# A change to a kernel

A Trainium2 kernel in raw Bass. Each change is traced through the code before it is run; then its result is given, and at the end why.

## The inputs

From the reference program:

~~~python
D_MODEL = 2048
BATCH = 1
SEQ = 256
DEPTH = 1
D_MIX = D_MODEL
D_LRU = D_MIX // 2
D_RWKV = D_MIX - D_LRU
LRU_HEADS = 8
LRU_HEAD_DIM = D_LRU // LRU_HEADS
CONV_WIDTH = 4
LRU_C = 8.0
RWKV_HEAD_DIM = 64
RWKV_HEADS = D_RWKV // RWKV_HEAD_DIM
DECAY_LORA = 64
AAA_LORA = 64
GATE_LORA = 160
RWKV_COLS = 3 * D_RWKV + DECAY_LORA + AAA_LORA + GATE_LORA
IN_COLS = 2 * D_LRU + RWKV_COLS
PEER_HEADS = 8
PEER_NKEYS = 128
PEER_EXPERTS = PEER_NKEYS * PEER_NKEYS
PEER_DQ = 256
PEER_DHALF = PEER_DQ // 2
PEER_TOPK = 16
PEER_BLOCK = 128
NORM_EPS = 1e-6
GN_EPS = 64e-5
kernel_name = "hybrid_rglru_rwkv7_peer"
~~~

The reference program's inputs, by name, type and shape:

~~~text
x: float32 [1, 256, 2048]
norm1_g: float32 [1, 2048]
w_in: float32 [1, 2048, 5408]
conv_w: float32 [1, 4, 1024]
conv_b: float32 [1, 1024]
lru_wa: float32 [1, 8, 128, 128]
lru_ba: float32 [1, 1024]
lru_wi: float32 [1, 8, 128, 128]
lru_bi: float32 [1, 1024]
lru_lambda: float32 [1, 1024]
rwkv_mu: float32 [1, 3360]
rwkv_w0: float32 [1, 1024]
rwkv_w2: float32 [1, 64, 1024]
rwkv_a0: float32 [1, 1024]
rwkv_a2: float32 [1, 64, 1024]
rwkv_g2: float32 [1, 160, 1024]
rwkv_k_k: float32 [1, 1024]
rwkv_k_a: float32 [1, 1024]
rwkv_r_k: float32 [1, 16, 64]
rwkv_lnx_w: float32 [1, 1024]
rwkv_lnx_b: float32 [1, 1024]
w_out: float32 [1, 2048, 2048]
norm2_g: float32 [1, 2048]
peer_wq: float32 [1, 2048, 2048]
peer_keys: float32 [1, 8, 2, 128, 128]
peer_u: float32 [1, 16384, 2048]
peer_v: float32 [1, 16384, 2048]
normf_g: float32 [2048]
~~~

## The kernel

This version passes the check below. Parts that the changes do not touch are left out, as marked.

~~~python
from contextlib import ExitStack
import numpy as np
import concourse.bass as bass
from concourse import mybir
F32 = mybir.dt.float32
F32R = mybir.dt.float32r
U32 = mybir.dt.uint32
BF16 = mybir.dt.bfloat16
ALU = mybir.AluOpType
ACT = mybir.ActivationFunctionType
AX_X = mybir.AxisListType.X
P = 128
SEQ = 256
NT2 = SEQ // P
D = 2048
KC = D // P
PIECE = 1024
D_LRU = 1024
CT = D_LRU // P
LORA_TILES = 3
GROUPS = 4
# ... lines 22 to 32 left out
for _name, _n in (("g1", KC), ("g2", KC), ("conv_w", 4 * CT), ("conv_b", CT), ("ba", CT), ("bi", CT),
                  ("lam", CT), ("mu", 27), ("w0", CT), ("a0", CT), ("k_k", CT), ("k_a", CT),
                  ("r_k", CT), ("lnw", CT), ("lnb", CT)):
# ... lines 36 to 38 left out
def w_in_order():
    def group(g):
        return [(kind, 2 * g + c) for kind in "rkv" for c in range(2)]
    lru = [(kind, c) for c in range(CT) for kind in ("xb", "gate")]
    order = [("lora", i) for i in range(LORA_TILES)] + group(0)
    for g in range(1, GROUPS):
        order += group(g) + lru[3 * (g - 1):3 * g]
    return order + lru[9:]
ORDER = w_in_order()
N_IN = len(ORDER)
N_OUT = KC
# ... lines 50 to 53 left out
T_OUT = N_IN
T_Q = T_OUT + N_OUT
# ... lines 56 to 65 left out
N_V_COLS = (PIECE, DD - PIECE)
# ... lines 67 to 73 left out
N_GATHER = 6
V_RAWS, V_HIS = 4, 3
V_FIRST, V_EVERY = 10, 6
N_ONEJ, N_ONEI, N_ONEG = 4, 10, 4
N_FIRST, N_CAST = 4, 4
# ... lines 79 to 84 stand in the diff
for _lv in range(1, 6):
    RWKV_JOBS += [f"y{_lv}_0", f"y{_lv}_1"] + (["m2_0", "m2_1"] if _lv == 1 else [])
    for _half in range(2):
        RWKV_JOBS += [f"{_kind}{_lv}_{_half}" for _kind in (("t", "tt") if _lv < 5 else ("tt",))]
CHUNK_BANKS = {"r0": 5, "r1": 6, "yc0": 7, "yc1": 2, "st": 3, "sa": 4}
# ... lines 90 to 92 left out
def psum_plan():
# ... lines 94 to 96 left out
    for g in range(GROUPS):
        for t in MARKS[g]:
            names.append(("tile", t, t % 2))
        for n, job in enumerate(RWKV_JOBS):
# ... lines 101 to 104 left out
    for c in range(CT):
        names.append(("lru", c, (2, 3, 6, 7)[c % 4]))
# ... lines 107 to 117 left out
    for name, i, bank in names:
# ... lines 119 to 121 left out
PLAN = psum_plan()
def full_counts():
    counts, out = [0] * 8, {}
    for (name, i), (bank, _) in PLAN.items():
# ... lines 126 to 130 left out
def hybrid_layer_kernel(nc, a, out):
    ctx = ExitStack()
    with ctx:
        sems = {}
        def sem(name):
            if name not in sems:
                sems[name] = ctx.enter_context(nc.semaphore(name))
            return sems[name]
# ... lines 139 to 157 left out
        scal = place("scal", [P, 64])
# ... lines 159 to 169 left out
        def ar(name, first, shape, dt=F32):
            assert first + int(np.prod(shape[1:])) * (2 if dt == BF16 else 4) // 4 <= ARENA_F, name
            return at(name, shape, dt, ARENA + 4 * first)
# ... lines 173 to 187 left out
        wai = nx("wai", [P, 2, CT, P])
        xc = nx("xc", [P, CT, SEQ])
        gate = nx("gate", [P, CT, SEQ])
        yR_hi = nx("yR_hi", [P, CT, SEQ], F32R)
        yR_lo = nx("yR_lo", [P, CT, SEQ], F32R)
        rkv = [nx(f"rkv{i}", [P, 3, 2, SEQ]) for i in range(2)]
        lora = nx("lora", [P, 3, SEQ])
        group_at = f[0]
# ... lines 196 to 222 left out
        Rm = ar("Rm", group_at, [P, 4, 64])
        SA = ar("SA", group_at + 256, [P, NT2, 4, 64])
        ST = [ar("ST0", group_at + 768, [P, 2, 64]), ST1]
        y_tm = ar("y_tm", inv_at, [P, NT2, 2, P])
        yT = ar("yT", inv_at + 512, [P, 2, SEQ])
        ysq = ar("ysq", ym_at, [P, 4, 64])
        x_sb = ar("x_sb", group_at, [P, NT2, D])
# ... lines 230 to 239 stand in the diff
        TK = TOPK_TILE * SEQ
        qT = [ar(f"qT{i}", TK + i * SEQ, [P, SEQ]) for i in range(2)]
        tk_s = ar("tk_s", TK + 512, [P, P])
        tk_cand = ar("tk_cand", TK + 640, [P, TOPK, TOPK])
        tk_cand2 = ar("tk_cand2", TK + 896, [P, TOPK * TOPK])
# ... lines 245 to 264 left out
        oneG = [at(f"oneG{i}", [P, TOK4, P], F32, raw_at + o)
                for i, o in enumerate((51200, 53248, 69632, 71680))]
# ... lines 267 to 280 left out
        assert 4 * DD * V_RAWS + 1024 <= 24576 and 24576 + 4 * DD * V_HIS <= 43008
        assert 59392 + 4 * DS * 3 >= 65536 + 768 and 59392 + 4 * DS * N_GATHER <= 73728
# ... lines 283 to 315 left out
        full = [sem(f"bank_full{i}") for i in range(8)]
# ... lines 317 to 326 left out
        hw0, ha0, hba, hbi, nsp = (scal[:, 6 + 8 * i:14 + 8 * i] for i in range(5))
        eps_c, gneps_c, ssq8 = scal[:, 46:47], scal[:, 47:48], scal[:, 48:56]
        p_number, minus_p, one_c = (scal[:, 56 + i:57 + i] for i in range(3))
# ... lines 330 to 332 left out
        def bank(name, i):
            return ps[:, PLAN[name, i][0]]
        def freed(name, i):
            return free[PLAN[name, i][0]]
        def wait_full(eng, name, i):
            b, n = PLAN[name, i]
            if name == "tile":
                eng.wait_ge(mm_done, 2 * i + 2)
            else:
                eng.wait_ge(full[b], FULLS[name, i])
        def wait_free(eng, name, i):
            b, n = PLAN[name, i]
            if n:
                eng.wait_ge(free[b], n)
        def wait_read(eng, name, i):
            b, n = PLAN[name, i]
# ... lines 349 to 353 left out
        LRU_HALF = (range(CT // 2), range(CT // 2, CT))
        def lru_part(x, h):
            return x[:, CT // 2 * h:CT // 2 * (h + 1), :]
        def dest(t):
# ... lines 358 to 360 left out
            return rkv[(c // 2) % 2][:, "rkv".index(kind), c % 2]
        @block.sync
        def _(sync):
            xv = a["x"].rearrange("o (t p) d -> p (o t) d", p=P)
            for t in range(NT2):
                for q in range(2):
                    part = slice(PIECE * q, PIECE * q + PIECE)
# ... lines 368 to 370 left out
                    sync.dma_start(cols[:, :], a["cols"]).then_inc(sem("cols_in"), 16)
            def load(n, src):
                if n >= NR:
                    sync.wait_ge(mm_done, n - NR + 1)
# ... lines 375 to 385 stand in the diff
            for t in range(N_U):
                for half in range(2):
                    load(2 * (T_U + t) + half, a["peer_u"][t, half])
            def load_v(k):
                i, half = k // 2, k % 2
                cols_v = slice(PIECE * half, PIECE * half + N_V_COLS[half])
# ... lines 392 to 443 left out
        def _(pool):
# ... lines 445 to 459 left out
            pool.dma_start(wai[:, 0], a["lru_wa"].rearrange("h i j -> i h j")).then_inc(
                sem("wai_in"), 16)
            pool.dma_start(wai[:, 1], a["lru_wi"].rearrange("h i j -> i h j")).then_inc(
                sem("wai_in"), 16)
            pool.dma_start(iota[:, :], a["consts"][:, P:2 * P]).then_inc(sem("iota_in"), 16)
            pool.wait_ge(sem("yR_lo"), GROUPS)
# ... lines 466 to 538 left out
        def _(act):
            def mark(ins, name, value):
                ins.then_inc(sem(name), 1)
                act.wait_ge(sem(name), value)
            def hi_piece(n, it=0, step=2 * NR):
# ... lines 544 to 546 left out
                nc.scalar.activation(hi[n % NR][:, :], raw[n % NR][:, :], ACT.Copy).then_inc(hi_done, 1)
            def norm_root(i):
                act.wait_ge(sem("ssq_done"), i)
                nc.scalar.activation(sd, ssq, ACT.Sqrt, scale=1.0 / D, bias=eps_c).then_inc(
# ... lines 551 to 567 left out
            for t in range(NT2):
# ... lines 569 to 573 left out
                nc.scalar.activation(sd[:, t:t + 1], ssq[:, t:t + 1], ACT.Sqrt, scale=1.0 / D,
                                     bias=eps_c).then_inc(sem("row_root"), 1)
# ... lines 576 to 579 left out
            def result(t):
                kind, c = ORDER[t]
                wait_full(act, "tile", t)
                pb = bank("tile", t)[:, 0:SEQ]
                if kind == "xb":
                    if c:
                        act.wait_ge(sem("conv_done"), c)
                    nc.scalar.activation(xpad[:, 3:3 + SEQ], pb, ACT.Copy).then_inc(freed("tile", t), 1)
                elif kind == "gate":
                    nc.scalar.activation(gate[:, c], pb, ACT.Gelu_apprx_tanh).then_inc(
                        freed("tile", t), 1)
                else:
                    q = SHIFTED.index(t)
                    if q >= 2:
                        wait_read(act, "tile", SHIFTED[q - 2])
                    nc.scalar.activation(mshift[q % 2][:, 1:1 + SEQ], pb, ACT.Copy,
                                         scale=col("mu", MU[t])).then_inc(sem("mu_done"), 1)
# ... lines 597 to 603 left out
            for t in range(9):
                tile(t)
                if t == 3:
                    wait_read(act, "tile", 2)
                    nc.scalar.activation(lora[0:64, 0], lora[0:64, 0], ACT.Tanh).then_inc(
                        sem("lora_act"), 1)
                    nc.scalar.activation(lora[:, 1:3], lora[:, 1:3], ACT.Tanh, scale=0.5).then_inc(
                        sem("lora_act"), 1)
                if t == 6:
                    act.wait_ge(sem("lam_abs"), 1)
                    nc.scalar.activation(sp[1], sp[0], ACT.Exp, scale=-1.0).then_inc(sem("lam_exp"), 1)
                    act.wait_ge(sem("lam_u"), 1)
                    nc.scalar.activation(sp[3], sp[2], ACT.Ln).then_inc(sem("lam_ln"), 1)
            for g in range(GROUPS):
                marks = list(MARKS[g])
# ... lines 619 to 621 left out
                for c in range(2):
                    if g == 0:
                        wait_read(act, "tile", ORDER.index(("k", c)))
                    ins = nc.scalar.activation(sq[:, c], rkv[g % 2][:, 1, c], ACT.Square,
                                               scale=col("k_k", 2 * g + c))
# ... lines 627 to 635 left out
                ins.then_inc(freed("zw", g), 1)
# ... lines 637 to 640 left out
                ins.then_inc(freed("za", g), 1)
                wait_read(act, "za", g)
                for c in range(2):
                    ins = nc.scalar.activation(k2[:, c], aT[:, c], ACT.Identity,
                                               scale=hka[:, 2 * g + c:2 * g + c + 1],
                                               bias=oka[:, 2 * g + c:2 * g + c + 1])
                ins.then_inc(sem("k2_factor"), 1)
                wait_full(act, "gate", g)
                nc.scalar.activation(gT[:, :, :].rearrange("p c t -> p (c t)"), bank("gate", g),
                                     ACT.Copy).then_inc(freed("gate", g), 1)
                if 1 in ROOM[g]:
                    his(marks[0])
                act.wait_ge(sem("scan_done"), g + 1)
                nc.scalar.activation(iP[:, :, :].rearrange("p c (k t) -> p (c k) t", t=CHUNK),
                                     P65[:, :, 1:65], ACT.Exp, scale=0.5 * EXPM).then_inc(
                    sem("ip_done"), 1)
                act.wait_ge(sem("ip_done"), g + 1)
                nc.scalar.activation(P65[:, :, :], P65[:, :, :], ACT.Exp, scale=-0.5 * EXPM).then_inc(
                    sem("p_done"), 1)
                if 1 in ROOM[g]:
                    result(marks.pop(0) - 1)
                nc.scalar.activation(scal[:, 63:64], eps_c, ACT.Sqrt)
                wait_full(act, "ss", g)
                nc.scalar.activation(kn[:, :], bank("ss", g)[:, 0:8], ACT.Sqrt).then_inc(
                    freed("ss", g), 1)
                m(2)
                m(3)
                for name, dst in (("vt", Vt), ("bt", Bt), ("kt", Kt)):
                    wait_full(act, name, g)
                    nc.scalar.activation(dst[:, :, :, :].rearrange("p c k t -> p (c k t)"),
                                         bank(name, g), ACT.Copy).then_inc(freed(name, g), 1)
                m(4)
                for lv in range(1, 6):
                    for name, dst in (("t", Tm), ("tt", TT)):
                        for half in range(2):
                            job = f"{name}{lv}_{half}"
                            if (job, g) not in PLAN:
                                continue
                            wait_full(act, job, g)
                            nc.scalar.activation(
                                dst[:, 4 * half:4 * half + 4].rearrange("p a b -> p (a b)"),
                                bank(job, g)[:, 0:4 * CHUNK], ACT.Copy).then_inc(freed(job, g), 1)
                for c in range(4):
                    rows = slice(64 * (1 - c % 2), 64 * (1 - c % 2) + 64)
                    for par in range(2):
                        wait_full(act, f"r{par}_{c}", g)
                        nc.scalar.activation(Rm[rows, par:4:2, :], bank(f"r{par}_{c}", g)[rows, 0:P].rearrange(
                            "p (a b) -> p a b", a=2), ACT.Copy).then_inc(freed(f"r{par}_{c}", g), 1)
                    m(6 + c)
                    if c % 2:
# ... lines 691 to 715 stand in the diff
                                         bias=nsp[:, c:c + 1])
                for c in LRU_HALF[h]:
# ... lines 718 to 729 stand in the diff
                    sem("yL_hi"), 1)
                hi_out(12 + h, 12 + h)
            hi_out(14, 2 * N_OUT + 1)
            nc.scalar.activation(scal[:, 63:64], eps_c, ACT.Sqrt)
            for t in range(NT2):
                for j in range(4):
                    wait_read(act, "out", 4 * t + j)
                    nc.scalar.activation(x2_sq[:, 4 * t + j], x2[:, t, j * 512:(j + 1) * 512], ACT.Square,
                                         accum_out=ssq8[:, 4 * t + j:4 * t + j + 1]).then_inc(
                        sem("squares_done"), 1)
                act.wait_ge(sem("row_sum"), NT2 + t + 1)
                nc.scalar.activation(sd[:, t:t + 1], ssq[:, t:t + 1], ACT.Sqrt, scale=1.0 / D,
                                     bias=eps_c).then_inc(sem("row_root"), 1)
            turned_hi("x2", "g2")
            def scores_out(t):
                wait_full(act, "sub", t)
                nc.scalar.activation(sub[:, :, t, :], bank("sub", t)[:, 0:2 * P].rearrange(
                    "p (a b) -> p a b", a=2), ACT.Copy).then_inc(freed("sub", t), 1)
            for t in range(N_Q):
# ... lines 749 to 753 left out
                nc.scalar.activation(qT[t % 2][:, :], bank("tile", T_Q + t)[:, 0:SEQ], ACT.Copy).then_inc(
                    freed("tile", T_Q + t), 1)
# ... lines 756 to 758 left out
            def scores_in(i, part=slice(0, SEQ)):
                wait_full(act, "tile", T_U + i)
                nc.scalar.activation(Zq[:, i // 4, part, i % 4], bank("tile", T_U + i)[:, part],
                                     ACT.Copy).then_inc(sem("z_in"), 1)
            for i in range(N_U):
# ... lines 764 to 776 left out
                if i == U_EXP:
                    act.wait_ge(sem("best_sub"), 1)
                    nc.scalar.activation(best[:, :, :, :], best[:, :, :, :], ACT.Exp).then_inc(
                        sem("best_exp"), 1)
                if i == U_FIRST:
                    for q in range(3):
                        wait_full(act, "idx", q)
                        nc.scalar.activation(idxT[:, q], bank("idx", q)[:, 0:SEQ], ACT.Copy).then_inc(
                            freed("idx", q), 1)
            def v_hi(k):
# ... lines 787 to 790 left out
                nc.scalar.activation(vhi[i % V_HIS][:, cols_v], vraw[i % V_RAWS][:, cols_v],
                                     ACT.Copy).then_inc(hi_done, 1)
            def one_hot_jt(g):
# ... lines 794 to 800 left out
                nc.scalar.activation(one_jt(g)[:, :, :], cast_tokens(g), ACT.Abs, bias=minus_p).then_inc(
                    sem("far_made"), 1)
                act.wait_ge(sem("far_made"), g // 2 + 1)
                nc.scalar.activation(one_jt(g)[:, :, :], one_jt(g)[:, :, :], ACT.Relu, scale=-1.0,
                                     bias=one_c).then_inc(sem("oneJT_made1"), 1)
            def gates_in(g):
                act.wait_ge(sem("gates_made"), g + 1)
                nc.scalar.activation(
                    Zq[:, :, TOK4 * g:TOK4 * g + TOK4, :].rearrange(
                        "p q t k -> p q (t k)").rearrange("p q (k t) -> p q k t", k=4),
                    gate_bank(g).rearrange("p (t q k) -> p q k t", t=TOK4, k=4), ACT.Copy).then_inc(
                    sem("gates_placed"), 1)
            def weights_turned(t):
                act.wait_ge(sem("wT_out"), t + 1)
                nc.scalar.activation(wT[:, t], sum_bank(t)[:, 0:P], ACT.Copy).then_inc(
# ... lines 816 to 838 left out
            def act_hi(q, part=slice(0, 4)):
                if q >= 2:
                    act.wait_ge(mm_done, 2 * T_V + 8 * (q - 1))
                nc.scalar.activation(
                    a_hi[q % 2][:, part, :].rearrange("p k (g t) -> p k g t", t=TOK4),
                    Zq[:, q].rearrange("p t k -> p (t k)").rearrange(
                        "p (g k t) -> p k g t", k=4, t=TOK4)[:, part], ACT.Copy).then_inc(
# ... lines 846 to 867 left out
            for t in range(NT2):
# ... lines 869 to 872 left out
                nc.scalar.activation(sd[:, t:t + 1], ssq[:, t:t + 1], ACT.Sqrt, scale=1.0 / D,
                                     bias=eps_c).then_inc(sem("row_root"), 1)
# ... lines 875 to 881 left out
        def _(dve):
# ... lines 883 to 888 left out
            def mark(ins, name, value):
                ins.then_inc(sem(name), 1)
                dve.wait_ge(sem(name), value)
            def out_of(ins, name, i):
                ins.then_inc(freed(name, i), 1)
                wait_read(dve, name, i)
            def lo_piece(n, it=0, step=2 * NR):
                dve.wait_ge(hi_done, it * step + (n + 1))
                V.tensor_tensor(lo[n % NR][:, :], raw[n % NR][:, :], hi[n % NR][:, :].bitcast(F32),
                                ALU.subtract).then_inc(lo_done, 1)
# ... lines 899 to 913 left out
            def turned_lo(job, gain):
                for j in range(8):
# ... lines 916 to 920 left out
                    ins.then_inc(freed(job, j), 1)
# ... lines 922 to 954 left out
            mark(ins, "identb_done", 1)
            def result(t):
                kind, c = ORDER[t]
                if kind == "xb":
                    wait_read(dve, "tile", t)
                    link(ts(xc[:, c], xpad[:, 3:3 + SEQ], col("conv_w", 3 * CT + c), col("conv_b", c),
                            ALU.mult, ALU.add))
                    link(stt(xc[:, c], xpad[:, 2:2 + SEQ], col("conv_w", 2 * CT + c), xc[:, c],
                             ALU.mult, ALU.add))
                    link(stt(xc[:, c], xpad[:, 1:1 + SEQ], col("conv_w", CT + c), xc[:, c],
                             ALU.mult, ALU.add))
                    mark(stt(xc[:, c], xpad[:, 0:SEQ], col("conv_w", c), xc[:, c],
                             ALU.mult, ALU.add), "conv_done", c + 1)
                elif kind != "gate":
                    q = SHIFTED.index(t)
                    dve.wait_ge(sem("mu_done"), q + 1)
                    out_of(stt(dest(t), bank("tile", t)[:, 0:SEQ], omu[:, MU[t]:MU[t] + 1],
                               mshift[q % 2][:, 0:SEQ], ALU.mult, ALU.add), "tile", t)
# ... lines 973 to 975 left out
            def tile(t):
                los(t)
                if t:
                    result(t - 1)
            for t in range(9):
                tile(t)
                if t == 4:
                    dve.wait_ge(sem("lora_act"), 2)
                    mark(ts(lora[:, 1:3], lora[:, 1:3], 0.5, 0.5, ALU.mult, ALU.add), "lora_done", 1)
                if t == 6:
                    link(ts(sp[5], colr("lam"), -1.0, None, ALU.mult))
                    mark(V.tensor_tensor(sp[0], colr("lam"), sp[5], ALU.max), "lam_abs", 1)
                    dve.wait_ge(sem("lam_exp"), 1)
                    mark(ts(sp[2], sp[1], 1.0, None, ALU.add), "lam_u", 1)
                    link(ts(sp[4], sp[2], -1.0, None, ALU.add))
                    link(V.tensor_tensor(sp[4], sp[1], sp[4], ALU.subtract))
                    link(V.reciprocal(sp[6], sp[2]))
                    link(V.tensor_tensor(sp[4], sp[4], sp[6], ALU.mult))
                    dve.wait_ge(sem("lam_ln"), 1)
                    link(V.tensor_tensor(sp[4], sp[4], sp[3], ALU.add))
# ... lines 996 to 1001 stand in the diff
                link(V.reciprocal(gsd[:, t], gsd[:, t]))
                link(V.tensor_tensor(yd, yd, gsd[:, t].unsqueeze(2).broadcast_to([P, 4, 64]),
                                     ALU.mult))
            dve.wait_ge(sem("blk_in"), 16)
# ... lines 1006 to 1008 left out
            for g in range(GROUPS):
                marks = list(MARKS[g])
                def m(step):
                    if step in ROOM[g]:
                        tile(marks.pop(0))
# ... lines 1014 to 1017 left out
                mark(V.memset(w65[:, :, 0:1], 0.0), "w65_ready", g + 1)
                wait_read(dve, "zw", g)
                link(ts(w65[:, :, 1:65], w65[:, :, 1:65], 1.0, None, ALU.add))
                mark(V.tensor_tensor_scan(P65[:, :, :].rearrange("p a b -> p (a b)"), d0scan[:, :],
# ... lines 1022 to 1027 left out
                mark(V.tensor_copy(sq[:, :, :].rearrange("p c (k i) -> p (c k) i", i=64),
# ... lines 1029 to 1035 left out
                mark(ins, "rk_done", g + 1)
# ... lines 1037 to 1043 left out
                mark(V.tensor_tensor(bt[:, :, :], bb[:, :, :], iP[:, :, :], ALU.mult), "bk_done", g + 1)
# ... lines 1045 to 1048 left out
                mark(V.tensor_tensor(ARt[:, 1].rearrange("p c (k t) -> p (c k) t", t=CHUNK),
# ... lines 1050 to 1077 left out
                for lv in range(1, 6):
# ... lines 1079 to 1091 left out
                    elif lv == 4:
                        result(mid - 1)
                for c in range(4):
# ... lines 1095 to 1106 left out
                    if c % 2:
# ... lines 1108 to 1119 left out
                        mark(V.tensor_reduce(gvar[:, t], ysq[:, :, :], AX_X, ALU.add),
# ... lines 1121 to 1125 left out
                los(marks[0])
                unit_rows(g, 1)
                dve.sem_inc(sem("y_rows_done"), 1)
                result(marks.pop(0) - 1)
                wait_full(dve, "yt", g)
                for c in range(2):
                    ins = ts(yT[:, c], bank("yt", g)[:, c * SEQ:(c + 1) * SEQ], cg("lnw", c),
                             cg("lnb", c), ALU.mult, ALU.add)
# ... lines 1134 to 1176 stand in the diff
                for j in chunks:
                    xs = x2[:, t, j * 512:(j + 1) * 512]
                    V.tensor_tensor(xs, xs, bank("out", 4 * t + j), ALU.add).then_inc(
                        freed("out", 4 * t + j), 1)
            def norm_rows(t):
# ... lines 1182 to 1193 left out
            def z_add(i, part=slice(0, SEQ), n=0):
                dve.wait_ge(sem("z_in"), i + n + 1)
                lo_part = slice(SEQ + part.start, SEQ + part.stop)
                V.tensor_tensor(Zq[:, i // 4, part, i % 4], bank("tile", T_U + i)[:, lo_part],
                                Zq[:, i // 4, part, i % 4], ALU.add).then_inc(freed("tile", T_U + i), 1)
# ... lines 1199 to 1316 left out
            def v_lo(k):
# ... lines 1318 to 1320 left out
                V.tensor_tensor(vlo[i % V_RAWS][:, cols_v], vraw[i % V_RAWS][:, cols_v],
                                vhi[i % V_HIS][:, cols_v].bitcast(F32), ALU.subtract).then_inc(lo_done, 1)
# ... lines 1323 to 1365 left out
            def act_lo(q, part=slice(0, 4), step=0):
                dve.wait_ge(sem("ahi_done"), step + 1 if q == 0 else 4 + q)
                V.tensor_tensor(
# ... lines 1369 to 1372 left out
                    ALU.subtract).then_inc(sem("alo_done"), 1)
# ... lines 1374 to 1435 left out
        def _(pe):
            def mm(o, lhsT, rhs, start, stop):
                return nc.tensor.matmul(o, lhsT, rhs, start=start, stop=stop, skip_group_check=True)
# ... lines 1439 to 1470 left out
            def wide_tile(t):
                wait_free(pe, "tile", t)
                for half in range(2):
                    n = 2 * t + half
                    pe.wait_ge(lo_done, n + 1)
                    for k in range(8):
                        kc = 8 * half + k
                        wh, wl = (w[n % NR][:, k * P:(k + 1) * P] for w in (hi, lo))
                        mm(bank("tile", t).rearrange("p (a t) -> p a t", a=2), wh, hT[:, :, kc],
                           kc == 0, False)
                        ins = mm(bank("tile", t)[:, 0:SEQ], wl, hT_hi[:, kc], False, kc == KC - 1)
                    ins.then_inc(mm_done, 1)
            def rows_out(n, act_hi, act_lo, banks, start, stop):
                for t in range(NT2):
                    ah, al = (x[:, t * P:(t + 1) * P] for x in (act_hi, act_lo))
                    for w, lhsT, s, e in ((hi[n % NR], ah, start, False), (lo[n % NR], ah, False, False),
                                          (hi[n % NR], al, False, stop)):
                        for j in range(2):
                            ins = mm(banks(t, j), lhsT, w[:, j * 512:(j + 1) * 512], s, e)
                ins.then_inc(mm_done, 1)
            def turn(i, job, rows):
                pe.wait_ge(sem("diag_done"), 2 * i + 2)
                for j in range(8):
                    wait_free(pe, job, j)
                    for c in range(2):
                        for t in range(NT2):
                            kc = 2 * j + c
                            ins = mm(bank(job, j)[:, c * SEQ + t * P:c * SEQ + (t + 1) * P],
                                     rows[:, t, kc * P:(kc + 1) * P], diag[t][:, :],
                                     c == 0 and t == 0, c == 1 and t == 1)
                    ins.then_inc(full[PLAN[job, j][0]], 1)
            for t in range(NT2):
                pe.wait_ge(sem("diag_done"), t + 1)
                for j in range(8):
                    if t == 0:
                        wait_free(pe, "x1", j)
                    for c in range(2):
                        kc = 2 * j + c
                        ins = mm(bank("x1", j)[:, c * SEQ + t * P:c * SEQ + (t + 1) * P],
                                 x_sb[:, t, kc * P:(kc + 1) * P], diag[t][:, :],
                                 c == 0 and t == 0, c == 1 and t == 1)
                    if t:
                        ins.then_inc(full[PLAN["x1", j][0]], 1)
            for t in range(9):
                tile(t, turning=None if t else "x1")
            pe.wait_ge(sem("blk_in"), 16)
# ... lines 1517 to 1522 stand in the diff
                    if step in ROOM[g]:
                        tile(marks[0], pieces=pieces)
                        if 1 in pieces:
                            marks.pop(0)
# ... lines 1527 to 1529 left out
                def done(ins, name):
                    ins.then_inc(full[PLAN[name, g][0]], 1)
# ... lines 1532 to 1536 left out
                for c in range(2):
                    izw = mm(ozw[:, c * SEQ:(c + 1) * SEQ], wa2[0:64, chans(c)], lora[0:64, 0],
                             c == 0, c == 1)
                    iza = mm(oza[:, c * SEQ:(c + 1) * SEQ], wa2[64:128, chans(c)], lora[64:128, 0],
# ... lines 1541 to 1544 left out
                for c in range(2):
                    for k in range(2):
                        ins = mm(o[:, c * SEQ:(c + 1) * SEQ], g2[:, k, chans(c)], lora[:, 1 + k],
# ... lines 1548 to 1552 left out
                for c in range(2):
                    for t in range(NT2):
                        q = 2 * c + t
                        ins = mm(o[:, 2 * q:2 * q + 2], sq[:, c, t * P:(t + 1) * P], blk[:, 0:P:64],
# ... lines 1557 to 1561 left out
                for q in range(4):
                    ins = mm(o[:, q * P:(q + 1) * P],
# ... lines 1564 to 1568 left out
                done(mm(o, blk, rk[:, :, :].rearrange("p c t -> p (c t)"), True, True), "bsum")
# ... lines 1570 to 1671 left out
                for c in range(4):
# ... lines 1673 to 1688 left out
                    if c < 3:
                        o = job(f"st_{c}")
                        for ct in range(2):
                            for par in range(2):
                                mm(o[half_rows(par), CHUNK * ct:CHUNK * ct + CHUNK],
                                   Kt[rows, ct, t, CHUNK * par:CHUNK * par + CHUNK],
                                   Vt[rows, ct, t, CHUNK * par:CHUNK * par + CHUNK], ct == 0, False)
                        if c:
                            mm(o[:, 0:P], ident[:, :], ST[c % 2][:, :, :].rearrange("p c q -> p (c q)"),
# ... lines 1698 to 1702 left out
                    for par in range(2):
                        wait_read(pe, f"r{par}_{c}", g)
                        for hl in (par, 2 + par):
                            ins = mm(osa[rows, 64 * hl:64 * hl + 64], TT[turned, head(hl) + t],
# ... lines 1707 to 1710 left out
                    else:
                        tile_part(marks[0], 0, 0, 2)
                    wait_read(pe, f"sa_{c}", g)
                    if c < 3:
                        for ct in range(2):
                            for par in range(2):
                                ins = mm(o[half_rows(par), CHUNK * ct:CHUNK * ct + CHUNK],
# ... lines 1718 to 1720 left out
                    if c % 2:
                        for hl in range(4):
                            for q in range(2):
                                part = half_rows(q)
                                ins = mm(oy[hl % 2][part, place(hl)], L1[part, head(hl) + t, 1],
# ... lines 1726 to 1728 left out
                    if c == 1:
                        tile_part(marks[0], 1, 0, 4)
                        oy = from_values(1)
                        tile_part(marks.pop(0), 1, 4, 8)
                    elif c < 3:
                        m(6 + c, (1,))
# ... lines 1735 to 1740 stand in the diff
                    for t in range(NT2):
# ... lines 1742 to 1757 stand in the diff
                            wait_free(pe, "out", 4 * t + 2 * half + j)
                yh, yl = (yR_hi, yR_lo) if c < CT else (yL_hi, yL_lo)
                if c < CT:
                    pe.wait_ge(sem("yR_lo"), c // 2 + 1)
                else:
                    pe.wait_ge(sem("yL_lo"), 1 if c < CT + CT // 2 else 2)
# ... lines 1764 to 1778 stand in the diff
                ah, al = (x[:, CT - 1, t * P:(t + 1) * P] for x in (yL_hi, yL_lo))
                for half in range(2):
                    n = n_last + half
                    for w, lhsT, e in ((hi[n % NR], ah, False), (lo[n % NR], ah, False),
                                       (hi[n % NR], al, True)):
                        for j in range(2):
                            ins = mm(bank("out", 4 * t + 2 * half + j), lhsT,
                                     w[:, j * 512:(j + 1) * 512], False, e)
                ins.then_inc(mm_done, 2) if t else ins.then_inc(sem("rows_out"), 1)
            for t in range(NT2):
                pe.wait_ge(sem("diag_done"), NT2 + t + 1)
                for j in range(8):
                    if t == 0:
                        wait_free(pe, "x2", j)
                    for c in range(2):
                        kc = 2 * j + c
                        ins = mm(bank("x2", j)[:, c * SEQ + t * P:c * SEQ + (t + 1) * P],
                                 x2[:, t, kc * P:(kc + 1) * P], diag[t][:, :],
                                 c == 0 and t == 0, c == 1 and t == 1)
                    if t:
                        ins.then_inc(full[PLAN["x2", j][0]], 1)
            def key_scores(t):
# ... lines 1801 to 1803 left out
                for tt in range(NT2):
                    ins = mm(bank("sub", t)[:, tt * P:(tt + 1) * P], qT[t % 2][:, tt * P:(tt + 1) * P],
                             keysT[:, t], tt == 0, tt == 1)
                ins.then_inc(full[PLAN["sub", t][0]], 1)
# ... lines 1808 to 1812 left out
            for i in range(N_U):
                if i == U_FIRST:
                    pe.wait_ge(sem("sel_done"), 1)
                    for q in range(3):
# ... lines 1817 to 1820 left out
                        ins.then_inc(full[PLAN["idx", q][0]], 1)
# ... lines 1822 to 1938 left out
~~~

## The check

Each version is built for the chip and then run in the instruction-level simulator with its race detector on. The run must end, and the outputs must be finite and agree with the reference within bounds. A version can fail by a data race, a semaphore race, a deadlock, NaN or inf, wrong values, a read of memory that it has not written, or a refusal by the build. The simulator fills memory that was never written with NaN and refuses most reads of bytes that still belong to an earlier tile.

## Change 1, to the kernel above

~~~diff
--- before.py
+++ after.py
@@ -79,6 +79,8 @@
 PICKS = HEADS * TOPK
 SHIFTED = [t for t, (kind, _) in enumerate(ORDER) if kind in ("lora", "r", "k", "v")]
 MU = {t: {"r": 0, "k": CT, "v": 2 * CT, "lora": 3 * CT}[ORDER[t][0]] + ORDER[t][1] for t in SHIFTED}
+OUT_ORDER = [(c, half) for half in range(2) for c in range(4)] + [
+    (c, half) for c in range(4, N_OUT) for half in range(2)]
 MARKS = [range(9, 18), range(18, 27), range(27, 36), range(36, N_IN)]
 RWKV_JOBS = ["zw", "za", "gate", "ss", "kb", "bsum", "vt", "bt", "kt",
              "m1_0", "m1_1", "m0_0", "m0_1", "m3_0", "m3_1", ]
@@ -230,10 +232,10 @@
         x_sq = ar("x_sq", group_at + 4096, [P, NT2, D])
         yL_hi = ar("yL_hi", group_at, [P, CT, SEQ], F32R)
         yL_lo = ar("yL_lo", group_at + 2048, [P, CT, SEQ], F32R)
-        lr = ar("lr", group_at + 4096, [P, CT, SEQ])
-        li = ar("li", group_at + 6144, [P, CT, SEQ])
-        la = ar("la", group_at + 8192, [P, CT, SEQ])
-        lt = ar("lt", group_at + 10240, [P, CT, SEQ])
+        lr = ar("lr", group_at + 4104, [P, CT, SEQ])
+        li = ar("li", group_at + 7696, [P, CT, SEQ])
+        la = ar("la", group_at + 9744, [P, CT, SEQ])
+        lt = ar("lt", group_at + 11792, [P, CT, SEQ])
         x2 = ar("x2", 0, [P, NT2, D])
         x2_sq = ar("x2_sq", 4096, [P, 8, 512])
         keysT = ar("keysT", 20480, [P, 2 * HEADS, NKEY])
@@ -375,11 +377,9 @@
                 sync.dma_start(raw[n % NR][:, :], src).then_inc(raw_in[n % NR], 16)
             for n in range(2 * N_IN):
                 load(n, a["w_in"][n // 2, n % 2])
-            for c in range(N_OUT):
+            for n, (c, half) in enumerate(OUT_ORDER):
                 ch = (c + CT) % KC
-                for half in range(2):
-                    load(2 * (T_OUT + c) + half,
-                         a["w_out"][ch * P:(ch + 1) * P, half * PIECE:(half + 1) * PIECE])
+                load(2 * T_OUT + n, a["w_out"][ch * P:(ch + 1) * P, half * PIECE:(half + 1) * PIECE])
             for t in range(N_Q):
                 for half in range(2):
                     load(2 * (T_Q + t) + half, a["wq"][t, half])
@@ -691,25 +691,23 @@
                         act.wait_ge(sem("gvar_done"), 2 * g + c // 2 + 1)
                         nc.scalar.activation(gsd[:, c // 2], gvar[:, c // 2], ACT.Sqrt, scale=1.0 / 64,
                                              bias=gneps_c).then_inc(sem("gsd_done"), 1)
-                if g == GROUPS - 1:
-                    result(N_IN - 1)
-                act.wait_ge(sem("y_f32"), g + 1)
-                nc.scalar.activation(yR_hi[:, 2 * g:2 * g + 2, :], yT[:, :, :], ACT.Copy).then_inc(
-                    sem("yR_hi"), 1)
-                assert not marks
+                if g < GROUPS - 1:
+                    act.wait_ge(sem("y_f32"), g + 1)
+                    nc.scalar.activation(yR_hi[:, 2 * g:2 * g + 2, :], yT[:, :, :], ACT.Copy).then_inc(
+                        sem("yR_hi"), 1)
+                assert not marks or g == GROUPS - 1
+            result(N_IN - 1)
             def hi_out(first, last):
                 for n in range(first, last + 1):
                     hi_piece(2 * T_OUT + n)
-            hi_out(2, 3)
-            act.wait_ge(sem("yR_lo"), GROUPS)
-            for c in range(CT):
-                wait_full(act, "lru", c)
-                nc.scalar.activation(lr[:, c], bank("lru", c)[:, 0:SEQ], ACT.Tanh, scale=0.5,
-                                     bias=hba[:, c:c + 1])
-                nc.scalar.activation(li[:, c], bank("lru", c)[:, SEQ:2 * SEQ], ACT.Tanh, scale=0.5,
-                                     bias=hbi[:, c:c + 1]).then_inc(freed("lru", c), 1)
-            hi_out(4, 5)
-            for h in range(2):
+            def lru_in(h):
+                for c in LRU_HALF[h]:
+                    wait_full(act, "lru", c)
+                    nc.scalar.activation(lr[:, c], bank("lru", c)[:, 0:SEQ], ACT.Tanh, scale=0.5,
+                                         bias=hba[:, c:c + 1])
+                    nc.scalar.activation(li[:, c], bank("lru", c)[:, SEQ:2 * SEQ], ACT.Tanh, scale=0.5,
+                                         bias=hbi[:, c:c + 1]).then_inc(freed("lru", c), 1)
+            def lru_decay(h):
                 for c in LRU_HALF[h]:
                     wait_read(act, "lru", c)
                     nc.scalar.activation(la[:, c], lr[:, c], ACT.Exp, scale=nsp[:, c:c + 1],
@@ -718,12 +716,23 @@
                     ins = nc.scalar.activation(lt[:, c], lr[:, c], ACT.Tanh, scale=psp[:, c:c + 1],
                                                bias=psp[:, c:c + 1])
                 ins.then_inc(sem("la_lt_done"), 1)
-                hi_out(6 + h, 6 + h)
+            nc.scalar.activation(scal[:, 63:64], eps_c, ACT.Exp)
+            lru_in(0)
+            hi_out(2, 3)
+            act.wait_ge(sem("y_f32"), GROUPS)
+            lru_decay(0)
+            nc.scalar.activation(yR_hi[:, 2 * GROUPS - 2:2 * GROUPS, :], yT[:, :, :], ACT.Copy).then_inc(
+                sem("yR_hi"), 1)
+            hi_out(4, 4)
+            lru_in(1)
+            hi_out(5, 6)
+            lru_decay(1)
+            hi_out(7, 8)
             for h in range(2):
                 act.wait_ge(sem("om_done"), h + 1)
                 mine = lru_part(lt, h)
                 nc.scalar.activation(mine, mine, ACT.Sqrt).then_inc(sem("om_root"), 1)
-            hi_out(8, 11)
+            hi_out(9, 11)
             for h in range(2):
                 act.wait_ge(sem("yL_f32"), h + 1)
                 nc.scalar.activation(lru_part(yL_hi, h), lru_part(lt, h), ACT.Copy).then_inc(
@@ -996,6 +1005,11 @@
                     link(stt(sp[4], sp[5], 0.0, sp[4], ALU.max, ALU.add))
                     link(ts(psp, sp[4], 4.0, None, ALU.mult))
                     link(ts(nsp, sp[4], -4.0, None, ALU.mult))
+            def low_rows(g):
+                dve.wait_ge(sem("yR_hi"), g + 1)
+                mark(V.tensor_tensor(yR_lo[:, 2 * g:2 * g + 2, :], yT[:, :, :],
+                                     yR_hi[:, 2 * g:2 * g + 2, :].bitcast(F32), ALU.subtract),
+                     "yR_lo", g + 1)
             def unit_rows(g, t):
                 yd = y_tm[:, t].rearrange("p c (h i) -> p (c h) i", h=2)
                 dve.wait_ge(sem("gsd_done"), 2 * g + t + 1)
@@ -1134,43 +1148,53 @@
                 out_of(ins, "yt", g)
                 link(V.tensor_tensor(yT[:, :, :], yT[:, :, :], bon[:, :, :], ALU.add))
                 mark(V.tensor_tensor(yT[:, :, :], yT[:, :, :], gT[:, :, :], ALU.mult), "y_f32", g + 1)
-                dve.wait_ge(sem("yR_hi"), g + 1)
-                mark(V.tensor_tensor(yR_lo[:, 2 * g:2 * g + 2, :], yT[:, :, :],
-                                     yR_hi[:, 2 * g:2 * g + 2, :].bitcast(F32), ALU.subtract),
-                     "yR_lo", g + 1)
+                if g < GROUPS - 1:
+                    low_rows(g)
             result(N_IN - 1)
             def lo_out(first, last):
                 for n in range(first, last + 1):
                     lo_piece(2 * T_OUT + n)
-            lo_out(2, 3)
-            for h in range(2):
+            def lru_input(h):
                 wait_read(dve, "lru", LRU_HALF[h][-1])
                 link(stt(lru_part(li, h), lru_part(li, h), 1.0, lru_part(xc, h), ALU.add, ALU.mult))
-            lo_out(4, 5)
-            for h in range(2):
+            def lru_square(h):
                 dve.wait_ge(sem("la_lt_done"), h + 1)
                 link(V.tensor_tensor(lru_part(lr, h), lru_part(la, h), lru_part(la, h), ALU.mult))
+            def lru_om(h):
                 mark(stt(lru_part(lt, h), lru_part(lr, h), 1.0, lru_part(lt, h), ALU.add, ALU.mult),
                      "om_done", h + 1)
-                lo_out(6 + h, 6 + h)
+            lo_out(2, 3)
+            lru_input(0)
+            lru_square(0)
+            lru_om(0)
+            low_rows(GROUPS - 1)
+            lo_out(4, 5)
+            lru_input(1)
+            lo_out(6, 6)
+            lru_square(1)
+            lo_out(7, 7)
+            lru_om(1)
+            lo_out(8, 8)
             for c in range(CT):
                 wait_read(dve, "tile", ORDER.index(("gate", c)))
             for h in range(2):
                 dve.wait_ge(sem("om_root"), h + 1)
                 link(stt(lru_part(li, h), lru_part(li, h), 0.5, lru_part(lt, h), ALU.mult, ALU.mult))
-                lo_out(8 + 2 * h, 8 + 2 * h)
-                for c in LRU_HALF[h]:
+                lo_out(9 + 4 * h, 9 + 4 * h)
+                for k, c in enumerate(LRU_HALF[h]):
                     link(V.tensor_tensor_scan(lr[:, c], la[:, c], li[:, c], 0.0, ALU.mult, ALU.add))
-                    if c == LRU_HALF[h][1]:
-                        lo_out(9 + 2 * h, 9 + 2 * h)
+                    if k % 2:
+                        lo_out(10 + 4 * h + k // 2, 10 + 4 * h + k // 2)
                 mark(V.tensor_tensor(lru_part(lt, h), lru_part(lr, h), lru_part(gate, h), ALU.mult),
                      "yL_f32", h + 1)
+                if h == 0:
+                    lo_out(12, 12)
             for h in range(2):
-                lo_out(12 + h, 12 + h)
                 dve.wait_ge(sem("yL_hi"), h + 1)
                 V.tensor_tensor(lru_part(yL_lo, h), lru_part(lt, h), lru_part(yL_hi, h).bitcast(F32),
                                 ALU.subtract).then_inc(sem("yL_lo"), 1)
-            lo_out(14, 2 * N_OUT + 1)
+                lo_out(16 + h, 16 + h)
+            lo_out(18, 2 * N_OUT + 1)
             dve.wait_ge(sem("x2_in"), 16)
             def add_rows(t, chunks):
                 dve.wait_ge(mm_done, 2 * T_Q) if t else dve.wait_ge(sem("rows_out"), 1)
@@ -1517,6 +1541,13 @@
             pe.wait_ge(sem("lora_w_in"), 48)
             pe.wait_ge(sem("identb_done"), 1)
             pe.wait_ge(sem("lora_done"), 1)
+            def lru_gates(c):
+                pe.wait_ge(sem("conv_done"), c + 1)
+                wait_free(pe, "lru", c)
+                for q in range(2):
+                    ins = mm(bank("lru", c)[:, q * SEQ:(q + 1) * SEQ], wai[:, q, c], xc[:, c],
+                             q == 0, q == 1)
+                ins.then_inc(full[PLAN["lru", c][0]], 1)
             for g in range(GROUPS):
                 marks = list(MARKS[g])
                 def m(step, pieces=(0, 1)):
@@ -1735,6 +1766,10 @@
                     else:
                         tile_part(marks[0], 0, 2, 8)
                         tile_part(marks[0], 1, 0, 8)
+                if g == GROUPS - 1:
+                    pe.wait_ge(sem("wai_in"), 32)
+                    for c in LRU_HALF[0]:
+                        lru_gates(c)
                 o = job("yt")
                 pe.wait_ge(sem("y_rows_done"), g + 1)
                 for c in range(2):
@@ -1742,16 +1777,8 @@
                         q = 2 * c + t
                         ins = nc.tensor.transpose(o[:, q * P:(q + 1) * P], y_tm[:, t, c], ident[:, :])
                 done(ins, "yt")
-            pe.wait_ge(sem("wai_in"), 32)
-            pe.wait_ge(sem("conv_done"), CT)
-            def lru_gates(c):
-                wait_free(pe, "lru", c)
-                for q in range(2):
-                    ins = mm(bank("lru", c)[:, q * SEQ:(q + 1) * SEQ], wai[:, q, c], xc[:, c],
-                             q == 0, q == 1)
-                ins.then_inc(full[PLAN["lru", c][0]], 1)
             def out_piece(c, half):
-                n = 2 * (T_OUT + c) + half
+                n = 2 * T_OUT + OUT_ORDER.index((c, half))
                 if c == 0:
                     for t in range(NT2):
                         for j in range(2):
@@ -1764,15 +1791,11 @@
                 pe.wait_ge(lo_done, n + 1)
                 rows_out(n, yh[:, c % CT], yl[:, c % CT],
                          lambda t, j: bank("out", 4 * t + 2 * half + j), c == 0, c == N_OUT - 1)
-            for c in range(4):
+            out_piece(*OUT_ORDER[0])
+            for c in LRU_HALF[1]:
                 lru_gates(c)
-            out_piece(0, 0)
-            for c in range(4, CT):
-                lru_gates(c)
-            out_piece(0, 1)
-            for c in range(1, N_OUT - 1):
-                for half in range(2):
-                    out_piece(c, half)
+            for c, half in OUT_ORDER[1:-2]:
+                out_piece(c, half)
             n_last = 2 * (T_OUT + N_OUT - 1)
             pe.wait_ge(lo_done, n_last + 2)
             for t in range(NT2):
~~~

### Trace

1. Hunks in order.
   - `OUT_ORDER`: half 0 of c=0..3, half 1 of c=0..3, then c=4..15 with both halves.
   - `lr`, `li`, `la`, `lt` move to group_at+4104, +7696, +9744 and +11792.
   - Sync loads w_out in `OUT_ORDER`.
   - ACT: the last `yR_hi` copy moves after `lru_decay(0)`, `wait_ge(sem("yR_lo"), GROUPS)` goes, and the lru work is split by half.
   - DVE: `low_rows` is factored out and the lru steps and `lo_out` calls are interleaved.
   - PE: `lru_gates(0..3)` moves before the last `yt`, and out pieces follow `OUT_ORDER`.

2. Is every weight piece used under the index it was loaded with? Entries 0..7 are (0,0),(1,0),(2,0),(3,0),(0,1),(1,1),(2,1),(3,1). Entry 8 is (4,0), 16 is (8,0), and 30 and 31 are (15,0) and (15,1). Sync loads `2 * T_OUT + n`; PE takes `2 * T_OUT + OUT_ORDER.index((c, half))`. `OUT_ORDER[0]`, then `[1:-2]`, covers 0..29. `n_last = 2 * (T_OUT + N_OUT - 1)` is relative 30, matching the tail. Each piece raises `mm_done` in n order, and the tail adds 2.

3. Do ACT and DVE produce each piece once? ACT relative pieces: 2-3, 4, 5-6, 7-8, 9-11, 12, 13, then 14-33. DVE: 2-3, 4-5, 6, 7, 8; for h=0, 9, 10 at k=1, 11 at k=3, 12; for h=1, 13, 14, 15; then 16, 17 and 18-33. Both are contiguous. Pieces 0 and 1 come from unprinted lines in both versions.

4. Ring waits. `V_FIRST` matters nowhere here; the ring size NR is left out. The asserts on raw space (`<= 24576` with 4096-byte tiles) suggest six slots, but do not prove it. With six, hi 6 needs piece 0, issued before `lru_gates(4)`, and ACT reaches it after `lru_in(1)`. Hi 7 and 8 need pieces 1 and 2, whose lo parts precede. Hi 9..11 need pieces 3..5. Piece 4 is (0,1), which waits for its output banks; the lru readings that free them were done by `lru_in(1)` earlier on ACT. Hi 14 needs piece 8, (4,0), with `yR_lo` at 3. Hi 22 needs piece 16, which needs `yL_lo` 1; DVE gives that before lo 16. No cycle appears with six slots.

5. Accumulation. Each "out" index 4t+2half+j is its own allocation. Start is `c == 0`, which is the first piece of each half (entries 0 and 4). Stop is in the tail. The Trainium skill's PSUM page says `first_mm` clears the has_written bits of the whole bank it touches; here each output fills one bank, so no other half is disturbed. A different half order between c values leaves the sums intact.

6. Readiness of activations: pieces 2 and 3 need `yR_lo` 2, entries 8..11 need 3, and entries 12..15 need 4. `low_rows(3)` follows `lru_om(0)` on DVE. It waits for `yR_hi` 4, which ACT issues after `lru_decay(0)`. Decay waits for `y_f32` 4, marked by DVE before all of this. That chain closes.

7. Half 0 of lru on ACT: `lru_in(0)` waits for full banks from `lru_gates(0..3)`. PE waits there for `conv_done` 1..4 and `wai_in` 32. N_IN is 3+24+16=43. The order puts lru[0..8] in groups 1-3, so xb 0..4 are in the list well before the tail. The last item is gate 7, so DVE `result(N_IN - 1)` is empty. xb 7 is tile 41, which DVE finishes through `result(marks.pop(0) - 1)` before waiting for `yt`. So `conv_done` 8 for `lru_gates(7)` arrives. PE's last tile, 42, needs lo pieces 84 and 85, which DVE makes before `unit_rows(g, 1)`, so that is not held by the move.

8. Could the move of `lru_gates` ahead of `yt` break the bank plan? `wait_free` waits for `free[b] >= n`, with n fixed by `psum_plan()`, where the lru names follow all groups. The lru banks are 2, 3, 6 and 7. If `yt` of group 3 were on one of them, PE would wait for a read of a tile it has not yet computed, a certain hang. `CHUNK_BANKS` does not list `yt`, and the lines that add it and pick its bank are left out. The printed lines leave this open. The chunk banks 7, 2, 3 and 6 are released by steps that do not need `yt`: yc by DVE's c=3 work, r1_3 by ACT's copy to `Rm`.

9. DVE half 0: `lru_input(0)` waits for lru 3's read; ACT runs its queue in strict FIFO, as the skill's PSUM page states, so lru 0..2 are read too. `lru_square(0)` waits for `la_lt_done` 1 and then overwrites `lr` half 0, which ACT has finished reading. `lru_om(0)` follows a `link`. Half 1 touches words 1024..2047 of each buffer, so ACT's `lru_in(1)` does not meet DVE's half 0. The lo pieces between `lru_square(1)` and `lru_om(1)` touch only the rings.

10. The arena: ranges from group_at are lr 4104..6152, li 7696..9744, la 9744..11792, lt 11792..13840; none overlap one another, nor yL_hi and yL_lo (0..4096). `lr` and `li` half 0 (4104..5128, 7696..8720) are now written while y_tm, yT, bon and gT of group 3 live. `Rm`, `SA` and ST0 end at +896. The holes 4096..4104 and 6152..7696 are left for something, and y_tm plus yT take 1024 words from `inv_at`, which would fit the second. `inv_at` and `ym_at` are left out, so the overlap cannot be computed. For yT, the last read is `low_rows(3)`, with no ACT wait before `lru_in(1)`, so it must lie outside the lr and li second halves also. The end, +13840, exceeds the old +12288 by 1552 words; `ar` asserts it against `ARENA_F`, whose total cannot be formed.

11. Wait removed with `yR_lo`: it protected yT against ACT and the group buffers. gT and bon are last read before `y_f32` 4, which gates `la` and `lt`. Pool's own `yR_lo` wait remains, and still implies ACT's `result(N_IN - 1)`, earlier on its queue. The dummy `ACT.Exp` writes scal column 63, the same scratch column as the Sqrt ones, and feeds nothing.

12. Weighing: the order, piece indices, semaphore counts and half splits all close. The riskiest accesses are the early `lr`/`li` writes beside group 3's buffers, and the `lru_gates` placement against `yt`'s bank. Neither is contradicted by a printed line; `act.wait_ge(sem("y_f32"), GROUPS)` closes the part for `la`, `lt` and both second halves, apart from yT. The forecast is a pass, with a hang from the bank plan next and a race in the arena after it.

Verdict before the run: it passes the check (chance of passing: 66 in 100).

### Result

The version deadlocked.

~~~text
DeadlockException: Deadlock detected!
simulate(): machine quiescent with 33 timeline(s) still parked — deadlock:
  core 0 I-16552: parked on SemWait { wait: SyncWait { sync_type: semaphore, id: 122, ant_name: Some("lo_done"), wait_mode: sem_ge_imm, wait_value: Some(100), wait_reg: None }, receive_overhead_ns: 29 }
  core 0 I-1828: parked on SemWait { wait: SyncWait { sync_type: semaphore, id: 108, ant_name: Some("bank_free0"), wait_mode: sem_ge_imm, wait_value: Some(24), wait_reg: None }, receive_overhead_ns: 8 }
  core 0 I-432: parked on SemWait { wait: SyncWait { sync_type: semaphore, id: 123, ant_name: Some("mm_done"), wait_mode: sem_ge_imm, wait_value: Some(100), wait_reg: None }, receive_overhead_ns: 0 }
  core 0 I-4341: parked on SemWait { wait: SyncWait { sync_type: semaphore, id: 222, ant_name: Some("yL_f32"), wait_mode: sem_ge_imm, wait_value: Some(2), wait_reg: None }, receive_overhead_ns: 8 }
~~~

## Trying a fix

ACT and DVE wait on each other. `2 * T_OUT` is 86, so PE's `lo_done` 100 awaits relative piece 13; `mm_done` 100 is that piece's matmul. ACT sits at `yL_f32` 2 in its last half loop: `hi_out(12 + h, 12 + h)` has issued 12, and 13 stands behind that wait. For h=1, the change makes DVE run `lo_out(9 + 4 * h, 9 + 4 * h)`, then 14 and 15, before it marks `yL_f32` 2; each needs its hi piece. DVE's own line is not among the four shown, and the owner of `bank_free0` 24 is not named. Step 3 checked the sets, not their order against semaphores. ACT must issue 13 to 15 before that wait; mending ACT keeps DVE's interleaving. Piece 16 can follow, since DVE takes it after `yL_hi` 1.

~~~diff
--- before.py
+++ after.py
@@ -738,6 +738,6 @@
                 nc.scalar.activation(lru_part(yL_hi, h), lru_part(lt, h), ACT.Copy).then_inc(
                     sem("yL_hi"), 1)
-                hi_out(12 + h, 12 + h)
-            hi_out(14, 2 * N_OUT + 1)
+                hi_out(12 + 4 * h, 15 + h)
+            hi_out(17, 2 * N_OUT + 1)
             nc.scalar.activation(scal[:, 63:64], eps_c, ACT.Sqrt)
             for t in range(NT2):
~~~

ACT issues 12 to 15 after the first `yL_hi`, 16 after the second, then 17 to 33: still each once. With a likely six-slot ring, hi 15 needs piece 9, which uses only `yR` activations and whose lo part DVE makes in half 0. Hi 22 needs `yL_lo` 1, given before lo 16. The cycle closes. What remains is a race or an overlap after this point that the hang hid, such as the longer arena range; a pass is likely. Chance of passing: 83 in 100.

The patched version passed the check.

The pass confirms that issuing 13 to 15 before the second `yL_f32` wait removes the deadlock; the patched version was not run on a chip. The patch cures the fault, adds no wait and keeps the change's other hunks; the second `yL_hi` copy now stands behind three more hi pieces. "ACT must" is too strong: DVE could take 13 to 15 after its mark, giving up that interleaving. "The cycle closes" is badly put: the patch breaks the cycle. The six-slot ring was a guess, since the line that sets `NR` is left out.

## Why change 1 failed

The rule is in the printed code: `lo_piece` waits on `hi_done` for `n + 1`, and each queue runs its steps in order, so a hi piece that DVE needs before a mark must not stand behind ACT's wait for that mark.

Before the change, `hi_out(8, 11)` preceded both `yL_f32` waits, and DVE needed no later piece before its second mark.

A chip would hang too: the Trainium skill's hang guide names unsatisfiable semaphore waits as a usual cause.

The trace in hindsight. Step 3 is true but stopped short: it showed each piece made once, and left the `yL_f32` and `yL_hi` waits between the calls out of its lists. Step 4's "No cycle appears with six slots" is false: it examined ring slots and PE readiness, never DVE's waits for ACT's hi pieces. Step 12's claim that the order closes is false for the same reason; the piece indices and half splits it names do close.

Steps 8 and 10 left the `yt` bank and arena placement open. The patched version has the same placement, and the check raised nothing against it.

To carry over. When paired work pieces are redistributed among other handshakes on two in-order queues, write both queues with their waits and marks interleaved, and check that every piece the consumer needs before a mark is issued by the producer before it waits for that mark.
